# A change to a kernel

A Trainium2 kernel in Tile. Each change is traced through the code before it is run; then its result is given, and at the end why.

## The inputs

From the reference program:

~~~python
D_MODEL = 1024
BATCH = 1
SEQ = 512
DEPTH = 2
D_SSD = D_MODEL
SSD_HEADDIM = 64
SSD_HEADS = D_SSD // SSD_HEADDIM
SSD_GROUPS = 4
SSD_HPG = SSD_HEADS // SSD_GROUPS
D_STATE = 128
SSD_CONV = 4
CHUNK = 128
D_FOX = D_MODEL
FOX_HEADDIM = 64
FOX_HEADS = D_FOX // FOX_HEADDIM
Q_BLOCK = 128
D_MIX = D_SSD + D_FOX
EVEN_SIZES = (D_MIX, D_SSD + 2 * SSD_GROUPS * D_STATE, SSD_HEADS, D_FOX, D_FOX, D_FOX, FOX_HEADS)
EVEN_IN = D_MIX + D_SSD + 2 * SSD_GROUPS * D_STATE + SSD_HEADS + 3 * D_FOX + FOX_HEADS
D_CONV = 2 * D_MODEL
CONV_WIDTH = 31
ODD_IN = 3 * D_CONV
N_EVEN = (DEPTH + 1) // 2
N_ODD = DEPTH // 2
EPS = 1e-6
kernel_name = "hybrid_ssd_fox_conformer_trunk"
_drawn_inputs = setup_inputs
def setup_inputs(seed: int = 0) -> dict:
    key = jax.random.key(seed)
    ks = jax.random.split(key, 20)
    f32 = jnp.float32
    def nrm(k, shape, scale):
        return jax.random.normal(k, shape, f32) * scale
    def gain(k, shape):
        return 1.0 + 0.02 * jax.random.normal(k, shape, f32)
    ne, no = N_EVEN, N_ODD
    x = jax.random.normal(ks[0], (BATCH, SEQ, D_MODEL), f32)
    dt0 = jnp.exp(jax.random.uniform(ks[5], (ne, SSD_HEADS), f32, minval=math.log(1e-3), maxval=math.log(1e-1)))
    e_dt_bias = dt0 + jnp.log(-jnp.expm1(-dt0))
    e_a_log = jnp.log(jax.random.uniform(ks[6], (ne, SSD_HEADS), f32, minval=1.0, maxval=16.0))
    return {
        "x": x,
        "e_norm_pre": gain(ks[1], (ne, D_MODEL)),
        "e_w_in": nrm(ks[2], (ne, D_MODEL, EVEN_IN), D_MODEL ** -0.5),
        "e_conv_w": nrm(ks[3], (ne, SSD_CONV, D_SSD + 2 * SSD_GROUPS * D_STATE), SSD_CONV ** -0.5),
        "e_conv_b": nrm(ks[4], (ne, D_SSD + 2 * SSD_GROUPS * D_STATE), 0.02),
        "e_dt_bias": e_dt_bias,
        "e_a_log": e_a_log,
        "e_d_skip": 1.0 + 0.1 * jax.random.normal(ks[7], (ne, SSD_HEADS), f32),
        "e_fgate_b": jax.random.uniform(ks[8], (ne, FOX_HEADS), f32, minval=1.0, maxval=6.0),
        "e_ssd_norm": gain(ks[9], (ne, D_SSD)),
        "e_w_out": nrm(ks[10], (ne, D_MIX, D_MODEL), D_MIX ** -0.5),
        "e_norm_post": gain(ks[11], (ne, D_MODEL)),
        "o_norm_pre": gain(ks[12], (no, D_MODEL)),
        "o_w_in": nrm(ks[13], (no, D_MODEL, ODD_IN), D_MODEL ** -0.5),
        "o_conv_w": nrm(ks[14], (no, CONV_WIDTH, D_CONV), CONV_WIDTH ** -0.5),
        "o_conv_b": nrm(ks[15], (no, D_CONV), 0.02),
        "o_ln_g": gain(ks[16], (no, D_CONV)),
        "o_ln_b": nrm(ks[17], (no, D_CONV), 0.02),
        "o_w_out": nrm(ks[18], (no, D_CONV, D_MODEL), D_CONV ** -0.5),
        "o_norm_post": gain(ks[19], (no, D_MODEL)),
    }
def setup_inputs(seed=0):
    import zlib
    import numpy as np
    out = dict(_drawn_inputs(seed))
    spreads = {}
    factors = {'e_ssd_norm': 3.458,
     'e_norm_post': 3.323,
     'o_norm_pre': 3.273,
     'o_ln_g': 14.768,
     'o_ln_b': 14.382,
     'o_norm_post': 17.001,
     'o_conv_b': 6.22}
    for name, (base, spread) in spreads.items():
        noise = np.random.default_rng([zlib.crc32(name.encode()), seed]).standard_normal(out[name].shape)
        drawn = base * np.exp(spread * noise) if base else spread * noise
        out[name] = __import__('jax').numpy.asarray(drawn.astype(out[name].dtype))
    for name, factor in factors.items():
        out[name] = (out[name] * factor).astype(out[name].dtype)
    return out
~~~

## The kernel

This version passes the check below. Parts that the changes do not touch are left out, as marked.

~~~python
from contextlib import ExitStack
import concourse.bass as bass
import concourse.tile as tile
from concourse import mybir
from concourse.masks import make_identity
from concourse._compat import with_exitstack
F32 = mybir.dt.float32
F32R = mybir.dt.float32r
BF16 = mybir.dt.bfloat16
AF = mybir.ActivationFunctionType
ALU = mybir.AluOpType
AX = mybir.AxisListType
P = 128
S = 512
D = 1024
NB = S // P
KT = D // P
EPS = 1e-6
NEG = -1e30
C_Z = 0
C_ZF = 1024
C_XS = 2048
C_B = 3072
C_C = 3584
C_DT = 4096
C_Q = 4112
C_K = 5136
C_V = 6160
C_F = 7184
# ... lines 30 to 36 left out
):
    nc = tc.nc
    V, G, A, T = nc.vector, nc.gpsimd, nc.scalar, nc.tensor
    x, out = x[0], out[0]
    e_w_in, e_w_out, o_w_in, o_w_out = e_w_in[0], e_w_out[0], o_w_in[0], o_w_out[0]
    cp = ctx.enter_context(tc.tile_pool(name="const", bufs=1))
    rp = ctx.enter_context(tc.tile_pool(name="raw", bufs=2))
    ep = ctx.enter_context(tc.tile_pool(name="early", bufs=3))
    eh = ctx.enter_context(tc.tile_pool(name="earlyh", bufs=1))
    qp = ctx.enter_context(tc.tile_pool(name="q", bufs=7))
    tp = ctx.enter_context(tc.tile_pool(name="t", bufs=56))
    hp = ctx.enter_context(tc.tile_pool(name="spill", bufs=8, space=bass.MemoryType.DRAM))
    lop = ctx.enter_context(tc.tile_pool(name="los", bufs=64, space=bass.MemoryType.DRAM))
    sp = ctx.enter_context(tc.tile_pool(name="small", bufs=8))
    pp = ctx.enter_context(tc.tile_pool(name="psum", bufs=8, space=bass.MemoryType.PSUM))
    ctx.enter_context(tc.manual_schedule(engines={mybir.EngineType.PE}))
    HP = 601
    LA = 5
    LB = 4
    LC = 2
    NZ = [2, 1]
    GLO = [3, 11]
    uid = [0]
    def nm(s):
        uid[0] += 1
        return f"{s}_{uid[0]}"
    def t2(s, dt=F32):
        return tp.tile([P, S], dt, tag="t", name=nm(s))
    def q8(s, shape, dt=F32R):
        return qp.tile([P] + shape, dt, tag="q", name=nm(s))
    def bank(s):
        return pp.tile([P, S], F32, tag="b", name=nm(s))
    def col(s, n=1, dt=F32, parts=P):
        return sp.tile([parts, n], dt, tag=f"c{n}", name=nm(s))
    def f32(t):
        return t.bitcast(F32)
    last_table = [None]
    def act(*a, **kw):
        if last_table[0] is None:
            i = A.activation(*a, **kw)
        else:
            with tc.issue_after(last_table[0]):
                i = A.activation(*a, **kw)
        last_table[0] = i.ins
        return i
    now = [0.0]
    def mm(o, l, r, start, stop):
        T.matmul(o, l, r, start=start, stop=stop, skip_group_check=True)
        now[0] += max(o.shape[-1] / 2400 + 0.014, 0.11)
    def tr(o, i, e):
        T.transpose(o, i, e)
        now[0] += 0.09
    def mm3(o, lh, ll, rh, rl, start, stop):
        mm(o, lh, rh, start, False)
        mm(o, lh, rl, False, False)
        mm(o, ll, rh, False, stop)
    def tok(b):
        return slice(b * P, (b + 1) * P)
    def split(hi, lo, src, hi_eng, lo_eng):
        hi_eng(hi, src)
        lo_eng.tensor_tensor(lo, src, f32(hi), ALU.subtract)
    def hilo(src, n=S, eng=None, s="hl", cast=None):
        h, l = t2(s + "h", F32R)[:, :n], t2(s + "l", F32R)[:, :n]
        split(h, l, src, cast or A.copy, eng or V)
        return h, l
    def load2(src, eng):
        ts = [t2("x") for _ in range(2)]
        for i in range(2):
            eng.dma_start(ts[i], src[:, i * S : (i + 1) * S])
        return ts
    def spill(t, s):
        d = hp.tile([P, S], F32, tag="h", name=nm(s))
        nc.sync.dma_start(d, t)
        return d
    def unspill(d, s):
        t = t2(s)
        nc.sync.dma_start(t, d)
        return t
    last_load, last_cast = [None], [None]
    def cast(hi, src):
        last_cast[0] = A.copy(hi, src).ins
    def wload(w, r0, nk, c0, n):
        raw = rp.tile([P, 1024], F32, tag="wr", name=nm("wr"))
        last_load[0] = nc.sync.dma_start(raw[:, : nk * n].rearrange("p (k f) -> p k f", k=nk),
                                         w[r0 : r0 + nk * P, c0 : c0 + n].rearrange("(k p) f -> p k f", p=P)).ins
        return raw
    def wtiles(small):
        if small:
            return [[t2("ws", F32R) for _ in range(2)] for _ in range(2)]
        q = q8("w", [2, 1024])
        return [[q[:, 0, :]], [q[:, 1, :]]]
    def lo_load(hl, lo):
        n = 1024 // len(hl[1])
        for i, t in enumerate(hl[1]):
            nc.sync.dma_start(f32(t), lo[:, i * n : (i + 1) * n])
    def wsplit(j):
        _, _, nk, _, n = j.spec
        hl = j.hl if j.lo is not None else wtiles(j.small)
        w = 1024 // len(hl[0])
        for i in range(len(hl[0])):
            src = j.raw[:, i * w : (i + 1) * w]
            if j.lo is not None:
                cast(hl[0][i], src)
            else:
                split(hl[0][i], hl[1][i], src, cast, j.eng)
        m = w // n
        return [lambda k, t=t: t[k // m][:, k % m * n : (k % m + 1) * n] for t in hl]
    def lo_ahead(js):
        def load(j):
            w, r0, nk, c0, n = j.spec
            t = ep.tile([P, 1024], F32, tag="e", name=nm("pre"))
            with tc.issue_after(last_load[0]):
                nc.sync.dma_start(t.rearrange("p (k f) -> p k f", k=nk),
                                  w[r0 : r0 + nk * P, c0 : c0 + n].rearrange("(k p) f -> p k f", p=P))
            return t
        def sub(t):
            h = eh.tile([P, 1024], F32R, tag="eh", name=nm("prh"))
            with tc.issue_after(last_cast[0]):
                A.copy(h, t)
            V.tensor_tensor(t.bitcast(F32R), t, f32(h), ALU.subtract)
        def store(j, t):
            j.lo = lop.tile([P, 1024], F32, tag="lo", name=nm("lo"))
            nc.sync.dma_start(j.lo, t)
# ... lines 160 to 162 left out
                sub(loaded[i - 2])
            if i > 2:
                store(js[i - 3], loaded[i - 3])
            if i < len(js):
                loaded.append(load(js[i]))
            yield
        store(js[-1], loaded[-1])
    jobs = []
    state = dict(loaded=0, split=0, run=0)
    ahead = {}
    class Job:
        def __init__(self, w, r0, nk, c0, n, run, eng=None):
            self.spec, self.run = (w, r0, nk, c0, n), run
            self.lo = None
            jobs.append(self)
            self.eng = eng or (V if len(jobs) % 2 else G)
            self.small = False
            if eng is V and len(jobs) % 16 in GLO:
                self.eng = G
    def load_to(n):
        while state["loaded"] < min(n, len(jobs)):
            j = jobs[state["loaded"]]
            j.raw = wload(*j.spec)
            if j.lo is not None:
                j.hl = wtiles(j.small)
                lo_load(j.hl, j.lo)
            state["loaded"] += 1
    def split_to(n):
        while state["split"] < min(n, len(jobs)):
            load_to(state["split"] + 1)
            j = jobs[state["split"]]
            with tc.high_priority(offset=100):
                j.w = wsplit(j)
            state["split"] += 1
        load_to(n + 1)
    def chunks():
        i = state["run"]
        split_to(i + 1)
        first = True
        for _ in jobs[i].run(*jobs[i].w):
            if first:
                split_to(i + 1 + ahead.get(i, 2))
                first = False
            yield
        state["run"] = i + 1
    early = iter(())
    done = {}
    class Steps:
        def __init__(self):
            self.todo = []
            self.credit = 0.0
            self.until = 0
        def add(self, name, fn, *needs, pe=True):
            self.todo.append((name, fn, needs, pe))
        def at(self, s):
            if any(n not in done for n, _ in s[2]):
                return None
            return max([0.0] + [done[n] + d for n, d in s[2]])
        def go(self, s):
            self.todo.remove(s)
            s[1]()
            done[s[0]] = now[0]
        def step(self):
            while True:
                s = next((s for s in self.todo if self.at(s) is not None and self.at(s) <= now[0]), None)
                if s is None:
                    return False
                self.go(s)
                if s[3]:
                    return True
        def chunk(self):
            left = 8 * (self.until - state["run"])
            self.credit += sum(s[3] for s in self.todo) / max(left, 8)
            while self.credit >= 1.0:
                self.credit = self.credit - 1.0 if self.step() else 0.99
                if self.credit == 0.99:
                    break
        def rest(self):
            while self.todo:
                if not self.step():
                    s = min((s for s in self.todo if self.at(s) is not None), key=self.at)
                    now[0] = max(now[0], self.at(s))
    def run(n, after=None):
        for _ in range(n):
            for c, _ in enumerate(chunks()):
                if after is not None:
                    after()
                i = state["run"]
                if 5 <= i < 13 or 26 <= i:
                    if (8 * i + c) % (16 if i >= JO else 7 if i >= 26 else 8) == 0:
                        next(early, None)
    def rstd_of(ss, n):
        v = col("var", ss.shape[-1])
        V.tensor_scalar(v, ss, 1.0 / n, EPS, ALU.mult, ALU.add)
        r = col("rstd", ss.shape[-1])
        G.tensor_tensor(r, v, mhalf.to_broadcast([P, ss.shape[-1]]), ALU.pow)
        return r
    def sumsq(src, dst=None):
        ss = col("ss") if dst is None else dst
        n = src.shape[-1]
        junk = t2("junk") if n <= S else q8("junk", [D], F32)
        A.activation(junk[:, :n], src, AF.Square, accum_out=ss)
        return ss
    def scaled(dst, xs):
        s2 = col("s2", 2)
        for i, t in enumerate(xs):
            sumsq(t, s2[:, i : i + 1])
        if len(xs) == 2:
            V.tensor_tensor(s2[:, 0:1], s2[:, 0:1], s2[:, 1:2], ALU.add)
        r = rstd_of(s2[:, 0:1], D)
        for t, u in zip(xs, dst):
            V.tensor_scalar(u, t, r, None, ALU.mult)
    def to_uT(uh, ul, half, us, g0):
        for kp in range(KT // 2):
            pb = bank("uT")
            for j in range(2):
                k = 2 * kp + j
                for b in range(2):
                    tr(pb[:, j * 256 + b * P : j * 256 + (b + 1) * P],
                                us[b][k // 4][:, k % 4 * P : (k % 4 + 1) * P], ident)
            for j in range(2):
                k = 2 * kp + j
                sl = slice(half * 256, half * 256 + 256)
                src = pb[:, j * 256 : (j + 1) * 256]
                g = g0[:, k : k + 1]
                A.activation(uh[k][:, sl], src, AF.Copy, scale=g)
                V.scalar_tensor_tensor(ul[k][:, sl], src, g, f32(uh[k])[:, sl], ALU.mult, ALU.subtract)
    xq = [q8("x", [2, D], F32) for _ in range(2)]
    xb = [xq[b // 2][:, b % 2, :] for b in range(NB)]
    v1 = cp.tile([88, P], F32, name="v1")
    v2 = cp.tile([64, P], F32, name="v2")
    nc.sync.dma_start(xb[0], x[tok(0), :])
    A.dma_start(v1[0:8, :], e_norm_pre[0].rearrange("(t p) -> t p", p=P))
    nc.sync.dma_start(xb[1], x[tok(1), :])
    ident = cp.tile([P, P], F32, name="ident")
    make_identity(nc, ident)
    mhalf = cp.tile([P, 1], F32, name="mhalf")
    G.memset(mhalf, -0.5)
    ones = cp.tile([P, P], F32, name="ones")
    G.memset(ones, 1.0)
    mrow = cp.tile([P, P], F32, name="mrow")
    G.memset(mrow, 0.0)
    G.affine_select(out=mrow, in_=mrow, compare_op=ALU.is_ge, fill=NEG, base=0,
                    pattern=[[-1, P]], channel_multiplier=1)
    maskT = cp.tile([P, P], F32, name="maskT")
    G.memset(maskT, 0.0)
    G.affine_select(out=maskT, in_=maskT, compare_op=ALU.is_ge, fill=NEG, base=0,
                    pattern=[[1, P]], channel_multiplier=-1)
    identr = cp.tile([P, P], F32R, name="identr")
    V.tensor_copy(identr, ident)
    identb = cp.tile([P, P], BF16, name="identb")
    V.tensor_copy(identb, ident)
    maskq = cp.tile([P, P], BF16, name="maskq")
    V.tensor_copy(maskq, mrow)
    raw = t2("wdt")
    G.memset(raw[:, : KT * 48], 0.0)
    r3 = raw[:, : KT * 48].rearrange("p (k f) -> p k f", k=KT)
    nc.sync.dma_start(r3[:, :, 0:16], e_w_in[:, C_DT : C_DT + 16].rearrange("(k p) f -> p k f", p=P))
    nc.sync.dma_start(r3[:, :, 32:48], e_w_in[:, C_F : C_F + 16].rearrange("(k p) f -> p k f", p=P))
    c0 = cp.tile([P, 8], F32, name="c0")
    pb = bank("pv")
    tr(pb[:, :8], v1[0:8, :], ident[:8, :8])
    V.tensor_copy(c0, pb[:, :8])
    ROWS = [(e_conv_b[0], 16), (e_ssd_norm[0], 8), (o_norm_pre[0], 8),
            (o_conv_b[0], 16), (o_ln_g[0], 16), (o_ln_b[0], 16)]
    o_cb, o_gssd, o_gpre1, o_cb1, o_lng, o_lnb = 8, 24, 32, 40, 56, 72
    dsk = cp.tile([P, 16], F32, name="dsk")
    bcol = cp.tile([48, 1], F32, name="bcol")
    scol = cp.tile([48, 1], F32, name="scol")
    kcol = cp.tile([48, 1], F32, name="kcol")
    alog = cp.tile([16, 1], F32, name="alog")
    c1 = cp.tile([P, 88], F32, name="c1")
    c2 = cp.tile([P, 64], F32, name="c2")
    cw = cp.tile([P, 496], F32, name="cw")
    def load_columns():
        G.memset(bcol, 0.0)
        G.memset(scol, -1.0)
        G.memset(scol[0:32, :], 1.0)
        G.memset(kcol, -1.0)
        A.dma_start(bcol[0:16, :], e_dt_bias[0].rearrange("(h o) -> h o", o=1))
        A.dma_start(bcol[32:48, :], e_fgate_b[0].rearrange("(h o) -> h o", o=1))
        A.dma_start(alog, e_a_log[0].rearrange("(h o) -> h o", o=1))
        A.dma_start(v2, e_conv_w[0].rearrange("k (t p) -> (k t) p", p=P))
        at = 8
        for src, n in ROWS:
            A.dma_start(v1[at : at + n, :], src.rearrange("(t p) -> t p", p=P))
            at += n
        A.dma_start(dsk, e_d_skip[0].partition_broadcast(P))
    def columns():
        pb = bank("pv")
        tr(pb[:, :88], v1, ident[:88, :88])
        tr(pb[:, 128:192], v2, ident[:64, :64])
        V.tensor_copy(c1, pb[:, :88])
        V.tensor_copy(c2, pb[:, 128:192])
    cvc = {}
    def conv_columns_load():
        v3 = cvc["v"] = t2("v3")
        nc.sync.dma_start(v3[:124, :].rearrange("p (a c) -> p a c", a=4),
                          o_conv_w[0].rearrange("k (t c) -> (k t) c", c=P).rearrange("(a p) c -> p a c", p=124))
    def conv_columns():
        v3 = cvc["v"]
        pb = bank("cw")
        for a in range(4):
            tr(pb[:, a * 124 : (a + 1) * 124], v3[:124, a * P : (a + 1) * P], ident[:124, :124])
        V.tensor_copy(cw, pb[:, :496])
        bm = col("bm")
        V.tensor_reduce(bm, c1[:, o_cb1 : o_cb1 + 16], AX.X, ALU.add)
        pb = bank("bm")
        mm(pb[:, 0:1], ones, bm, True, True)
        bs = col("bs")
        V.tensor_scalar(bs, pb[:, 0:1], -1.0 / 2048, None, ALU.mult)
        V.tensor_scalar(c1[:, o_cb1 : o_cb1 + 16], c1[:, o_cb1 : o_cb1 + 16], bs, None, ALU.add)
    uh = [t2("uh", F32R) for _ in range(KT)]
    ul = [t2("ul", F32R) for _ in range(KT)]
    def fm_chunks(pb, m, wh, wl, uh, ul, sl=slice(0, S)):
        for k in range(KT):
            mm3(pb[:m, sl], wh(k), wl(k), uh[k][:, sl], ul[k][:, sl], k == 0, k == KT - 1)
            yield
    def fm_job(w, c0, evac, uh, ul, eng=None):
        def go(wh, wl):
            pb = bank("m")
            yield from fm_chunks(pb, P, wh, wl, uh, ul)
            evac(pb)
        return Job(w, 0, KT, c0, P, go, eng)
    bcx, zs, yT, oT, vv, qk = {}, {}, {}, {}, {}, {}
    def conv4(pb, ti):
        acc = t2("cv")
        w = [c2[:, k * 16 + ti : k * 16 + ti + 1] for k in range(4)]
        with tc.high_priority(offset=HP):
            A.activation(acc, pb, AF.Identity, bias=c1[:, o_cb + ti : o_cb + ti + 1], scale=w[3])
            for s in range(1, 4):
                V.scalar_tensor_tensor(acc[:, s:], pb[:, : S - s], w[3 - s], acc[:, s:], ALU.mult, ALU.add)
        return acc
    BASE = {"B": (C_B, 8), "C": (C_C, 12), "x": (C_XS, 0)}
    def xbc(kind, i):
        base, t0 = BASE[kind]
        def evac(pb):
            bcx[kind, i] = conv4(pb, t0 + i)
            done[kind, i] = now[0]
        return fm_job(e_w_in, base + i * P, evac, uh, ul)
    def z_ssd(ch):
        pbs = []
        def go(k2, wh, wl):
            if k2 == 0:
                pbs.extend(bank("tm") for _ in range(NB))
            for j in range(2):
                k = 2 * k2 + j
                for b in range(NB):
                    mm(pbs[b], uh[k][:, tok(b)], wh(j), k == 0, False)
                    mm(pbs[b], uh[k][:, tok(b)], wl(j), False, False)
                    mm(pbs[b], ul[k][:, tok(b)], wh(j), False, k == KT - 1)
                    if k == KT - 1:
                        if b == 0:
                            zs[ch] = q8("zs", [NB, S], F32)
                        A.copy(zs[ch][:, b, :], pbs[b])
                        if b == NB - 1:
                            done["z", ch] = now[0]
                    yield
        for k2 in range(KT // 2):
            Job(e_w_in, 2 * k2 * P, 2, C_Z + ch * S, S, lambda wh, wl, k2=k2: go(k2, wh, wl))
    def v_proj(ch):
        pbs = []
        def go(k4, wh, wl):
            if k4 == 0:
                pbs.extend(bank("tm") for _ in range(2))
            for j in range(4):
                k = 4 * k4 + j
                for b in range(NB):
                    o = pbs[b // 2][:, b % 2 * 256 : b % 2 * 256 + 256]
                    mm(o, uh[k][:, tok(b)], wh(j), k == 0 and b % 2 == 0, False)
                    mm(o, uh[k][:, tok(b)], wl(j), False, False)
                    mm(o, ul[k][:, tok(b)], wh(j), False, k == KT - 1)
                    if b % 2 == 1:
                        if k == KT - 1:
                            vv[ch, b // 2] = hilo(pbs[b // 2])
                            done["v", ch] = now[0]
                        yield
        for k4 in range(2):
            Job(e_w_in, 4 * k4 * P, 4, C_V + ch * 256, 256, lambda wh, wl, k4=k4: go(k4, wh, wl))
    def z_fox(j):
        def evac(pb):
            oT[j] = t2("zf")
            A.copy(oT[j], pb)
            done["zf", j] = now[0]
        fm_job(e_w_in, C_ZF + j * P, evac, uh, ul)
    def qk_proj(j):
        def evac_q(pq):
            for s in range(2):
                h = 2 * j + s
                src = slice(64 * s, 64 * s + 64)
                QS, QX = t2("QS", F32R), t2("QX", F32R)
                A.mul(QS[0:64, :], pq[src, :], 0.125)
                V.scalar_tensor_tensor(QS[64:128, :], pq[src, :], 0.125, f32(QS)[0:64, :], ALU.mult, ALU.subtract)
                V.tensor_copy(QX[0:64, :], f32(QS)[0:64, :])
                G.memset(f32(QX)[64:68, :], 1.0)
                nc.sync.dma_start(f32(QX)[66:68, :], f32(chl)[32 + h : 33 + h, :, :])
                qk["q", h] = (QS, QX)
                done["q", h] = now[0]
        def evac_k(pk):
            for s in range(2):
                h = 2 * j + s
                src = slice(64 * s, 64 * s + 64)
                KS, KX = t2("KS", F32R), t2("KX", F32R)
                A.copy(KS[0:64, :], pk[src, :])
                V.tensor_tensor(KX[0:64, :], pk[src, :], f32(KS)[0:64, :], ALU.subtract)
                V.tensor_copy(KS[64:128, :], f32(KS)[0:64, :])
                G.memset(f32(KX)[64:68, :], 1.0)
                nc.sync.dma_start(f32(KX)[64:66, :], f32(chl)[64 + h : 65 + h, :, :])
                qk["k", h] = (KS, KX)
                done["k", h] = now[0]
        fm_job(e_w_in, C_Q + j * P, evac_q, uh, ul)
        fm_job(e_w_in, C_K + j * P, evac_k, uh, ul)
    RES = 6
    leads = []
    def out_proj(w, stages, nk, gpost, resid, done, hooks):
        hl = {}
        at = [0] * len(stages)
        def need(i, k):
            fn = stages[i][0]
            while at[i] < min(k + 1, nk):
                r = fn(at[i])
                if i == len(stages) - 1:
                    hl[at[i]] = r
                at[i] += 1
        def lead_in():
            most = max(lead for _, lead in stages)
            for k in range(most):
                for i, (_, lead) in enumerate(stages):
                    need(i, k + lead - most)
        def step(pb, b, k, wh, wl):
            h, l = hl[k]
            mm(pb, h[:, tok(b)], wh, k == 0, False)
            mm(pb, h[:, tok(b)], wl, False, False)
            mm(pb, l[:, tok(b)], wh, False, k == nk - 1)
        pb0, pb1, o0, s0, last = [], [], [], [], []
        xr = {}
# ... lines 499 to 543 left out
        def finish(b):
            ss = sumsq(pb1[b])
            y1 = [o0[b], t2("y1")]
            V.tensor_tensor(y1[1], pb1[b], gpost[1], ALU.mult)
            V.tensor_tensor(ss, ss, s0[b], ALU.add)
            r = rstd_of(ss, D)
            for f in range(2):
                V.scalar_tensor_tensor(y1[f], y1[f], r, xr[b][f], ALU.mult, ALU.add)
            done(b, y1)
# ... lines 553 to 579 left out
    def resid0(b):
        return load2(x[tok(b), :], nc.sync)
    def done0(b, y1):
        x1.append([spill(t, "x1") for t in y1])
        u = [t2("u") for _ in range(2)]
        scaled(u, y1)
        us1.append(u)
    def start1():
        for k in range(KT):
            uh1[k], ul1[k] = t2("uh1", F32R), t2("ul1", F32R)
        to_uT(uh1, ul1, 0, us1[0:2], c1[:, o_gpre1 : o_gpre1 + 8])
    JO = len(jobs)
# ... lines 592 to 594 left out
    NT = 16
    acc, hs, part, pv, sz = {}, {}, {}, {}, {}
    sums = []
    NPS = [0] * 8
    NPT = [10] * 8
    NPE = [0] * 8
    PACE_DVE = 1.03
    PACE_POOL = 0.45
    LEAD = 8
    MAN1 = False
    NSMALL = 4
    ENG1 = V
    def val_job(j):
        def evac(pb):
            pv[j] = pb
        fm_job(o_w_in, j * P, evac, uh1, ul1, ENG1)
    def gate_job(j):
        def evac(pb):
            glu(j, pv.pop(j), pb)
        fm_job(o_w_in, 2048 + j * P, evac, uh1, ul1, ENG1)
# ... lines 615 to 618 left out
        def product():
            with tc.high_priority(offset=HP):
                hs[j] = t2("h1")
                V.tensor_tensor(hs[j], pv, sg, ALU.mult)
                hs["t", j] = clock[0]
# ... lines 624 to 632 left out
        def evac(pb):
            if j >= 8:
                sz[j] = t2("sz")
            else:
                if j % 4 == 0:
                    sz["q"] = q8("sz", [4, S], F32)
                sz[j] = sz["q"][:, j % 4, :]
            if NT - 1 in hs:
                act(sz[j], pb, AF.Silu)
            else:
                A.copy(sz[j], pb)
        fm_job(o_w_in, 4096 + j * P, evac, uh1, ul1, ENG1)
    def w31(k, j):
        return cw[:, k * 16 + j : k * 16 + j + 1]
    clock = [0]
    later = []
    def defer(n, fn):
        later.append((clock[0] + n, fn))
    def tap_job(j):
        n = NPE[j // 2]
        def diagonals():
            ts = []
            for i in range(n):
                if i % 4 == 0:
                    ts.append(t2("dg"))
                A.activation(ts[-1][:, tok(i % 4)], ident, AF.Copy, scale=w31(30 - i, j))
            return [ts]
        def go(ts):
            a = pacc[j] = bank("acc")
            for i in range(n):
                mm(a[:, i:], ts[i // 4][:, tok(i % 4)], hs[j][:, : S - i], i == 0, i == n - 1)
                yield
            pacc["t", j] = clock[0]
# ... lines 666 to 670 left out
        def prod(i):
            if i < n * len(js):
                j, s = js[i % len(js)], s0 + i // len(js)
                prs[i] = t2("prod")
                A.activation(prs[i][:, s:], hs[j][:, : S - s], AF.Copy, scale=w31(30 - s, j))
# ... lines 676 to 693 left out
    def pool_stream():
        for j in range(NT):
            while j not in hs or clock[0] < hs["t", j] + (3 if j > 1 else 0):
                yield
            yield from pool_adds((j,), 1, NPT[j // 2] - 1, False)
    def take(j):
        while not part.get(j) or clock[0] < part[j][0][1] + 4:
            yield False
        return part[j].pop(0)[0]
    def lane(l):
        for j in range(l, NT, 2):
# ... lines 705 to 719 left out
            else:
# ... lines 721 to 723 left out
                s += 1
            yield True
            for s in range(s, 31):
                V.scalar_tensor_tensor(a[:, s:], h[:, : S - s], w31(30 - s, j), a[:, s:], ALU.mult, ALU.add)
                yield True
            o = acc[j] = t2("cvo")
            if m:
                a2 = yield from take(j)
                V.tensor_tensor(o, a, a2, ALU.add)
                yield True
            defer(2, lambda j=j, a=a: tile_end(j, a))
    def tile_end(j, a):
# ... lines 736 to 756 left out
    def tap():
        for _ in range(2):
            turn[0] ^= 1
            if next(lanes[turn[0]], False):
                return True
        return False
    credit = [0.0, 0.0]
    def tick():
        clock[0] += 1
        while later and later[0][0] <= clock[0]:
            later.pop(0)[1]()
        credit[0] += PACE_DVE
        credit[1] += PACE_POOL
        while credit[0] >= 1:
            credit[0] = credit[0] - 1 if tap() else 0
        while credit[1] >= 1:
            credit[1] -= 1
            next(pool, None)
    zi = 0
    for j in range(NT):
        val_job(j)
        gate_job(j)
        while zi < min(NT, j - LEAD + 2):
            z_job(zi)
            zi += 1
    rest = [j for j in range(NT) if NPE[j // 2]]
    while zi < NT or rest:
        if rest:
            tap_job(rest.pop(0))
        if zi < NT - (NZ[0] + NZ[1] if rest else 0):
            z_job(zi)
            zi += 1
    JO1 = len(jobs)
    st = {}
    def stats1():
        pb = bank("st")
        parts = [tot, sums[-2], sums[-1]]
        for b in range(NB):
            for i in range(2):
                o = pb[:, 4 * i + b : 4 * i + b + 1]
                for n, t in enumerate(parts):
                    mm(o, t[i][:, tok(b)], ones[:, 0:1], n == 0, n == 2)
        mq = st["mq"] = col("mq", 8)
        V.tensor_scalar(mq, pb[:, :8], 1.0 / 2048, None, ALU.mult)
        va = col("va", 4)
        V.tensor_tensor(va, mq[:, :4], mq[:, :4], ALU.mult)
        V.tensor_tensor(va, mq[:, 4:8], va, ALU.subtract)
        V.tensor_scalar(va, va, 0.0, EPS, ALU.max, ALU.add)
        rs = st["r"] = col("rstd4", 4)
        G.tensor_tensor(rs, va, mhalf.to_broadcast([P, 4]), ALU.pow)
        for i, c in enumerate((mq, rs)):
            dm = st["d", i] = t2("dm")
            for b in range(NB):
                V.tensor_scalar(dm[:, tok(b)], ident, c[:, b : b + 1], None, ALU.mult)
    def stats2():
        for i, n in enumerate(("mu", "rs")):
            st[n] = bank(n)
            for b in range(NB):
                mm(st[n][:, tok(b)], ones, st["d", i][:, tok(b)], True, True)
    act1 = {}
    def lnorm(j):
        t = acc.pop(j)
        V.tensor_tensor(t, t, st["mu"], ALU.subtract)
        V.tensor_tensor(t, t, st["rs"], ALU.mult)
        act1[j] = t2("s")
        act(act1[j], t, AF.Silu, bias=c1[:, o_lnb + j : o_lnb + j + 1], scale=c1[:, o_lng + j : o_lng + j + 1])
    def lgate(j):
        G.tensor_tensor(act1[j], act1[j], sz[j], ALU.mult)
    def done1(b, y1):
        for f in range(2):
            nc.sync.dma_start(out[tok(b), f * S : (f + 1) * S], y1[f])
    out_proj(o_w_out, [(lnorm, LA), (lgate, LB), (lambda j: hilo(act1.pop(j)), LC)],
             NT, gpost1, lambda b: [unspill(d, "x1") for d in x1[b]], done1, {})
    split_order = []
    first = [bank("dtf"), bank("m"), bank("m"), bank("m")]
    dh, dl = t2("dh", F32R)[:, : KT * 48], t2("dl", F32R)[:, : KT * 48]
    wdt = [lambda k, t=t: t[:, k * 48 : (k + 1) * 48] for t in (dh, dl)]
    us = [[xb[b][:, :S], xb[b][:, S:]] for b in range(NB)]
    load_to(1)
    for b in range(2):
        scaled([xb[b]], [xb[b]])
    nc.sync.dma_start(xb[2], x[tok(2), :])
    load_to(2)
    nc.sync.dma_start(xb[3], x[tok(3), :])
    split(dh, dl, raw[:, : KT * 48], A.copy, G)
    load_columns()
    to_uT(uh, ul, 0, us[0:2], c0)
    split_to(3)
    ws = [wdt] + [jobs[i].w for i in range(3)]
    def together(js, half):
        gens = [fm_chunks(first[i], P if i else 48, *ws[i], uh, ul, slice(half * 256, half * 256 + 256)) for i in js]
        for _ in zip(*gens):
            pass
        for g in gens:
            for _ in g:
                pass
    together((0, 1), 0)
    for b in range(2, 4):
        scaled([xb[b]], [xb[b]])
    columns()
    to_uT(uh, ul, 1, us[2:4], c0)
    together((2,), 0)
    together((3,), 0)
    together((0, 1), 1)
    together((2,), 1)
    together((3,), 1)
    state["run"] = 3
    pdt = first[0]
    split_to(4)
    def row(s, dt=F32):
        return t2(s, dt)[:48, :]
    v = row("v")
    V.tensor_scalar(v, pdt[:48, :], bcol, scol, ALU.add, ALU.mult)
    ab = row("ab")
    A.activation(ab, v, AF.Abs)
    e = row("e")
    act(e, ab, AF.Exp, scale=-1.0)
    acol = cp.tile([16, 1], F32, name="acol")
    act(acol, alog, AF.Exp)
    V.tensor_scalar(kcol[0:16, :], acol, -1.0, None, ALU.mult)
    u1 = row("u1")
    V.tensor_scalar(u1, e, 1.0, None, ALU.add)
    ln = row("ln")
    act(ln, u1, AF.Ln)
    ru = row("ru")
    V.reciprocal(ru, u1)
    d1 = row("d1")
    V.tensor_scalar(d1, u1, 1.0, None, ALU.subtract)
    V.tensor_tensor(d1, e, d1, ALU.subtract)
    V.tensor_tensor(d1, d1, ru, ALU.mult)
    V.tensor_tensor(ln, ln, d1, ALU.add)
    spl = row("spl")
    V.scalar_tensor_tensor(spl, v, 0.0, ln, ALU.max, ALU.add)
    lnd = row("lnd")
    V.tensor_scalar(lnd[0:16, :], spl[0:16, :], 1e-37, None, ALU.max)
    act(lnd[0:16, :], lnd[0:16, :], AF.Ln)
    da = row("da")
    V.tensor_scalar(da, spl, kcol, None, ALU.mult)
    keep = row("keep")
    G.memset(keep, 1.0)
    G.memset(keep[0:16, :].rearrange("p (c l) -> p c l", l=P)[:, :, 0:1], 0.0)
    cs = row("cs")
    V.tensor_tensor_scan(cs, keep, da, 0.0, ALU.mult, ALU.add)
    chl = cp.tile([80, 2, S], F32R, name="chl")
    csh, csl = chl[:, 0, :], chl[:, 1, :]
    A.copy(csh[0:48, :], cs)
    V.tensor_tensor(csl[0:48, :], cs, f32(csh)[0:48, :], ALU.subtract)
    V.tensor_scalar(chl[64:80], f32(chl)[32:48], -1.0, None, ALU.mult)
    stk = t2("stk")
    G.memset(stk, 0.0)
    V.tensor_tensor(stk[32:48, :], lnd[0:16, :], cs[0:16, :], ALU.subtract)
    ee = row("ee")
    for c in range(NB):
        act(ee[0:16, tok(c)], cs[0:16, tok(c)], AF.Exp, bias=cs[0:16, (c + 1) * P - 1 : (c + 1) * P], scale=-1.0)
    V.tensor_tensor(stk[0:16, :], spl[0:16, :], ee[0:16, :], ALU.mult)
    act(stk[96:112, :], cs[0:16, :], AF.Exp)
    tk = cp.tile([P, NB, P], F32, name="tk")
    cdec = cp.tile([P, 16, NB], F32, name="cdec")
    dg = sp.tile([16, 16, NB], F32, tag="dg", name="dg", bufs=1)
    cse = cs[0:16, :].rearrange("p (c l) -> p c l", l=P)[:, :, P - 1]
    V.tensor_tensor(dg, ident[0:16, 0:16].unsqueeze(2).to_broadcast([16, 16, NB]),
                    cse.unsqueeze(1).to_broadcast([16, 16, NB]), ALU.mult)
    for i, (kind, k) in enumerate((("B", 0), ("C", 0), ("x", 0))):
        bcx[kind, k] = conv4(first[1 + i], BASE[kind][1] + k)
        done[kind, k] = now[0]
    done["dt"] = now[0]
    def decay_chain():
        pb = bank("tk")
        for c in range(NB):
            tr(pb[:, tok(c)], stk[:, tok(c)], ident)
        V.tensor_copy(tk, pb.rearrange("p (c f) -> p c f", c=NB))
        pb = bank("cd")
        mm(pb[:, :64], ones[0:16, :], dg.rearrange("p h c -> p (h c)"), True, True)
        act(cdec.rearrange("p h c -> p (h c)"), pb[:, :64], AF.Exp)
    def v4(t):
        return t.rearrange("p (c h d) -> p c h d", c=2, h=4)
    def h4(t):
        return t.rearrange("p (h d) -> p h d", h=4)
    def q256(t, c):
        return t[c // 2][:, c % 2 * 256 : c % 2 * 256 + 256]
    SG = {}
    def silus(g):
        st = SG[g] = {}
        Bf, Cf = bcx.pop(("B", g)), bcx.pop(("C", g))
        st["x"] = [bcx.pop(("x", 2 * g + i)) for i in range(2)]
        for t in (Bf, Cf, *st["x"]):
            act(t, t, AF.Silu)
        if g < 2:
            act(zs[g], zs[g], AF.Silu)
        st["Bf"] = Bf
        st["B"] = hilo(Bf, eng=G)
        st["C"] = hilo(Cf, eng=G)
    def x_tokens(g, i):
        def hb(q, c0):
            ap = tk[:, c0 : c0 + 2, q * 32 + 4 * g : q * 32 + 4 * g + 4]
            return ap.unsqueeze(3).to_broadcast([P, 2, 4, 64])
        st = SG[g]
        st["hb"] = hb
        pb = bank("xt")
        for j in range(2):
            for f in range(2):
                tr(pb[:, j * 256 + f * P : j * 256 + (f + 1) * P], st["x"][f][:, tok(2 * i + j)], ident)
        with tc.high_priority(offset=HP):
            st.setdefault("xd", []).append(hilo(pb))
            a = t2("xe")
            V.tensor_tensor(v4(a), v4(pb), hb(0, 2 * i), ALU.mult)
            y = t2("y")
            db = dsk[:, 4 * g : 4 * g + 4].unsqueeze(1).unsqueeze(3).to_broadcast([P, 2, 4, 64])
            V.tensor_tensor(v4(y), v4(pb), db, ALU.mult)
        st.setdefault("xe", []).append(hilo(a, eng=G))
        st.setdefault("y", []).append(y)
        if i == 1:
            del st["x"]
    def b_tokens(g):
        Bf = SG[g].pop("Bf")
        pb = bank("Bt")
        for c in range(3):
            tr(pb[:, tok(c)], Bf[:, tok(c)], ident)
        with tc.high_priority(offset=HP):
            SG[g]["Bt"] = hilo(pb[:, :384], 384)
    def cbT(g):
        st = SG[g]
        cb = bank("cb")
        for c in range(NB):
            mm3(cb[:, tok(c)], st["B"][0][:, tok(c)], st["B"][1][:, tok(c)], st["C"][0][:, tok(c)], st["C"][1][:, tok(c)], True, True)
        st["cb"] = t2("cbs")
        with tc.high_priority(offset=HP):
            A.copy(st["cb"], cb)
    def states(g):
        S_ = SG[g]
        st = [bank("st") for _ in range(2)]
        Bth, Btl = S_["Bt"]
        for c in range(3):
            eh, el = [q256([p[i] for p in S_["xe"]], c) for i in range(2)]
            mm3(q256(st, c), Bth[:, tok(c)], Btl[:, tok(c)], eh, el, True, True)
        H, HH, HL = [[t2(n, dt) for _ in range(2)] for n, dt in (("H", F32), ("HH", F32R), ("HL", F32R))]
        for c in range(3):
            h = q256(H, c)
            if c == 0:
                A.copy(h, q256(st, 0))
            else:
                dec = cdec[:, 4 * g : 4 * g + 4, c].unsqueeze(2).to_broadcast([P, 4, 64])
                V.tensor_tensor(h4(h), h4(q256(H, c - 1)), dec, ALU.mult)
                V.tensor_tensor(h, h, q256(st, c), ALU.add)
            if c:
                w = slice(0, 512 if c == 1 else 256)
                split(HH[c // 2][:, w], HL[c // 2][:, w], H[c // 2][:, w], A.copy, V)
        S_["H"] = HH, HL
    def yoff(g):
        st = SG[g]
        y = st["y"]
        Ch, Cl = st["C"]
        HH, HL = st.pop("H")
        yo = [bank("yo") for _ in range(2)]
        for c in range(1, NB):
            mm3(q256(yo, c), Ch[:, tok(c)], Cl[:, tok(c)], q256(HH, c - 1), q256(HL, c - 1), True, True)
        t = t2("yo")
        eb = tk[:, 1, 96 + 4 * g : 96 + 4 * g + 4].unsqueeze(2).to_broadcast([P, 4, 64])
        V.tensor_tensor(h4(t[:, 256:]), h4(yo[0][:, 256:]), eb, ALU.mult)
        V.tensor_tensor(y[0][:, 256:], y[0][:, 256:], t[:, 256:], ALU.add)
        t = t2("yo")
        V.tensor_tensor(v4(t), v4(yo[1]), st["hb"](3, 2), ALU.mult)
        V.tensor_tensor(y[1], y[1], t, ALU.add)
    ms = {}
    def seg(h):
        bc = bank("bc")
        sel = identr[0:16, h : h + 1].to_broadcast([16, P])
        mm(bc, sel, csh[0:16, :], True, False)
        mm(bc, sel, csl[0:16, :], False, True)
        s = t2("seg")
        for c in range(NB):
          with tc.high_priority(offset=HP):
            V.scalar_tensor_tensor(s[:, tok(c)], bc[:, tok(c)], tk[:, c, 32 + h : 33 + h], maskT, ALU.add, ALU.add)
        act(s, s, AF.Exp)
        ms[h] = s
    def mprod(h):
        s = ms[h]
        V.tensor_tensor(s, s, SG[h // 4]["cb"], ALU.mult)
        ms[h] = hilo(s, eng=G)
    def ydiag(h):
        st = SG[h // 4]
        hh = h % 4
        if hh == 0:
            st["yd"] = [bank("yd") for _ in range(2)]
        mh, ml = ms.pop(h)
        for c in range(NB):
            o = q256(st["yd"], c)[:, hh * 64 : hh * 64 + 64]
            xh, xl = [q256([p[i] for p in st["xd"]], c)[:, hh * 64 : hh * 64 + 64] for i in range(2)]
            mm3(o, mh[:, tok(c)], ml[:, tok(c)], xh, xl, True, True)
    def gate(g):
        st = SG[g]
        y, yd = st["y"], st["yd"]
        ss = col("ss", 4)
        for c in range(NB):
            ys = q256(y, c)
            V.tensor_tensor(ys, ys, q256(yd, c), ALU.add)
            V.tensor_tensor(ys, ys, zs[g // 2][:, c, g % 2 * 256 : g % 2 * 256 + 256], ALU.mult)
            sumsq(ys, ss[:, c : c + 1])
        r = rstd_of(ss, 256)
        for c in range(NB):
            V.tensor_scalar(q256(y, c), q256(y, c), r[:, c : c + 1], None, ALU.mult)
    def to_yT(g, f):
        y = SG[g]["y"]
        pb = bank("yT")
        for c in range(NB):
            tr(pb[:, tok(c)], q256(y, c)[:, f * P : (f + 1) * P], ident)
        k = 2 * g + f
        yT[k] = t2("yT")
        with tc.high_priority(offset=HP):
          A.activation(yT[k], pb, AF.Copy, scale=c1[:, o_gssd + k : o_gssd + k + 1])
        if f == 1:
            del SG[g]
    def fox_silus(a):
        for j in range(4 * a, 4 * a + 4):
            act(oT[j], oT[j], AF.Silu)
    def heads(h):
        seg(h)
        mprod(h)
    def ssd(steps):
        add = steps.add
        add("tk", decay_chain, ("dt", 18))
        for g in range(4):
            need = [(("B", g), 1), (("C", g), 1), (("x", 2 * g), 1), (("x", 2 * g + 1), 1)]
            if g < 2:
                need.append((("z", g), 0))
            add(("silu", g), lambda g=g: silus(g), *need, pe=False)
            add(("xt", g, 0), lambda g=g: x_tokens(g, 0), (("silu", g), 9), ("tk", 3))
            add(("xt", g, 1), lambda g=g: x_tokens(g, 1), (("xt", g, 0), 0))
            add(("Bt", g), lambda g=g: b_tokens(g), (("silu", g), 9))
            add(("cb", g), lambda g=g: cbT(g), (("silu", g), 15))
            for h in range(4 * g, 4 * g + 4):
                need = [(("cb", g), 1)]
                if h > 3:
                    need.append((("yd", h - 4), 0))
                add(("seg", h), lambda h=h: heads(h), *need)
                if h % 4 == 0:
                    add(("st", g), lambda g=g: states(g), (("xt", g, 1), 15), (("Bt", g), 5))
                need = [(("seg", h), 15), (("xt", g, 1), 12)]
                if h % 4:
                    need.append((("yd", h - 1), 0))
                elif g:
                    need.append((("gate", g - 1), 3))
                add(("yd", h), lambda h=h: ydiag(h), *need)
                if h % 4 == 1:
                    add(("yo", g), lambda g=g: yoff(g), (("st", g), 15))
            add(("gate", g), lambda g=g: gate(g), (("yd", 4 * g + 3), 0), (("yo", g), 0), (("silu", g // 2), 0), pe=False)
            for f in range(2):
                add(("yT", g, f), lambda g=g, f=f: to_yT(g, f), *([(("yT", g, 0), 0)] if f else [(("gate", g), 15)]))
    def attention(steps):
        pr, ph, pl = {}, {}, {}
        def sa(h, i):
            QS, QX = qk["q", h]
            KS, KX = qk["k", h]
            L = P * (i + 1)
            qs = tok(i)
            ps = bank("s")
            mm(ps[:, :L], QS[:, qs], KS[:, :L], True, False)
            mm(ps[:, :L], QX[0:68, qs], KX[0:68, :L], False, False)
            mm(ps[:, L - P : L], identb, maskq, False, True)
            nmx = col("nmx")
            V.tensor_reduce(nmx, ps[:, :L], AX.X, ALU.max, negate=True)
            p = pr[h, i] = t2("pr")
            rs = col("rs")
            act(p[:, :L], ps[:, :L], AF.Exp, bias=nmx, accum_out=rs)
            ri = col("ri")
            V.reciprocal(ri, rs)
            G.tensor_scalar(p[:, :L], p[:, :L], ri, 1.0, ALU.mult, ALU.mult)
            if i == NB - 1:
                del qk["q", h], qk["k", h]
        def sb(h, i):
            if i == 0:
                ph[h], pl[h] = q8("ph", [NB, S]), q8("pl", [NB, S])
            p = pr.pop((h, i))
            pb = bank("pT")
            for kb in range(i + 1):
                tr(pb[:, tok(kb)], p[:, tok(kb)], ident)
            src = pb.rearrange("p (k q) -> p k q", k=NB)[:, : i + 1, :]
            split(ph[h][:, : i + 1, tok(i)], pl[h][:, : i + 1, tok(i)], src, A.copy, V)
        def sc(h):
            po = bank("o")
            hh, hl = ph.pop(h), pl.pop(h)
            for kb in range(NB):
                vh, vl = vv[h // 4, kb // 2]
                hs = slice(kb % 2 * 256 + h % 4 * 64, kb % 2 * 256 + h % 4 * 64 + 64)
                d = slice(kb * P, S)
                mm3(po[0:64, d], vh[:, hs], vl[:, hs], hh[:, kb, d], hl[:, kb, d], kb == 0, kb == NB - 1)
            rows = slice(64 * (h % 2), 64 * (h % 2) + 64)
            V.tensor_tensor(oT[h // 2][rows, :], oT[h // 2][rows, :], po[0:64, :], ALU.mult)
        add = steps.add
        for h in range(16):
            if h in (0, 8):
                add(("fs", h // 8), lambda a=h // 8: fox_silus(a), (("zf", h // 2 + 3), 1), pe=False)
            for i in range(NB):
                need = [(("q", h), 9), (("k", h), 9)]
                if 4 * h + i >= 6:
                    b = 4 * h + i - 6
                    need.append((("sb", b // 4, b % 4), 0))
                add(("sa", h, i), lambda h=h, i=i: sa(h, i), *need)
            for i in range(NB):
                need = [(("sa", h, i), 8)]
                if i:
                    need.append((("sb", h, i - 1), 0))
                elif h > 1:
                    need.append((("sc", h - 2), 1))
                add(("sb", h, i), lambda h=h, i=i: sb(h, i), *need)
            add(("sc", h), lambda h=h: sc(h), (("sb", h, 3), 6), (("v", h // 4), 5), (("fs", h // 8), 3))
    early = lo_ahead(jobs[J1 : J1 + 48])
    run(1)
    steps = Steps()
# ... lines 1166 to 1176 left out
    for i in range(NSMALL):
        jobs[J1 + i].small = True
        jobs[J1 + i].eng = V if i % 2 else G
    for i in range(8):
# ... lines 1181 to 1210 left out
_INS = ["x", "e_norm_pre", "e_w_in", "e_conv_w", "e_conv_b", "e_dt_bias", "e_a_log", "e_d_skip", "e_fgate_b",
        "e_ssd_norm", "e_w_out", "e_norm_post", "o_norm_pre", "o_w_in", "o_conv_w", "o_conv_b", "o_ln_g",
        "o_ln_b", "o_w_out", "o_norm_post"]
_OUTS = [((1, 512, 1024), "float32")]
def kernel(**inputs):
# ... lines 1216 to 1222 left out
    for name in _INS:
        a = _np.ascontiguousarray(inputs[name])
        arrays[f"in_{name}_dram"] = a
        args.append(nc.dram_tensor(f"in_{name}_dram", a.shape, _mybir.dt.from_np(a.dtype), kind="ExternalInput").ap())
    for i, (shape, dtype) in enumerate(_OUTS):
        dt = _mybir.dt.from_np(_np.dtype(dtype))
        args.append(nc.dram_tensor(f"out_{i}_dram", shape, dt, kind="ExternalOutput").ap())
# ... lines 1230 to 1235 left out
~~~

## The check

Each version is built for the chip and then run in the instruction-level simulator with its race detector on. The run must end, and the outputs must be finite and agree with the reference within bounds. A version can fail by a data race, a semaphore race, a deadlock, NaN or inf, wrong values, a read of memory that it has not written, or a refusal by the build. The simulator fills memory that was never written with NaN and refuses most reads of bytes that still belong to an earlier tile. Tile gives a tile its slot at its first write; tiles of one tag take their slots in the order in which the code first writes them, while other ready work may be reordered; a deadlock over slots is found when the kernel is built.

## Change 1, to the kernel above

~~~diff
--- before.py
+++ after.py
@@ -300,7 +300,7 @@
     G.memset(mhalf, -0.5)
     ones = cp.tile([P, P], F32, name="ones")
     G.memset(ones, 1.0)
-    mrow = cp.tile([P, P], F32, name="mrow")
+    mrow = t2("mrow")[:, :P]
     G.memset(mrow, 0.0)
     G.affine_select(out=mrow, in_=mrow, compare_op=ALU.is_ge, fill=NEG, base=0,
                     pattern=[[-1, P]], channel_multiplier=1)
@@ -308,8 +308,6 @@
     G.memset(maskT, 0.0)
     G.affine_select(out=maskT, in_=maskT, compare_op=ALU.is_ge, fill=NEG, base=0,
                     pattern=[[1, P]], channel_multiplier=-1)
-    identr = cp.tile([P, P], F32R, name="identr")
-    V.tensor_copy(identr, ident)
     identb = cp.tile([P, P], BF16, name="identb")
     V.tensor_copy(identb, ident)
     maskq = cp.tile([P, P], BF16, name="maskq")
@@ -902,6 +900,12 @@
     A.copy(csh[0:48, :], cs)
     V.tensor_tensor(csl[0:48, :], cs, f32(csh)[0:48, :], ALU.subtract)
     V.tensor_scalar(chl[64:80], f32(chl)[32:48], -1.0, None, ALU.mult)
+    cs2 = cp.tile([48, S], F32R, name="cs2")
+    sel2 = cp.tile([48, 16], F32R, name="sel2")
+    G.memset(f32(cs2), 0.0)
+    V.tensor_copy(cs2[0:16, :], f32(csh)[0:16, :])
+    V.tensor_copy(cs2[32:48, :], f32(csl)[0:16, :])
+    V.tensor_tensor(sel2, ident[0:48, 0:16], ident[0:48, 32:48], ALU.add)
     stk = t2("stk")
     G.memset(stk, 0.0)
     V.tensor_tensor(stk[32:48, :], lnd[0:16, :], cs[0:16, :], ALU.subtract)
@@ -1020,9 +1024,7 @@
     ms = {}
     def seg(h):
         bc = bank("bc")
-        sel = identr[0:16, h : h + 1].to_broadcast([16, P])
-        mm(bc, sel, csh[0:16, :], True, False)
-        mm(bc, sel, csl[0:16, :], False, True)
+        mm(bc, sel2[:, h : h + 1].to_broadcast([48, P]), cs2, True, True)
         s = t2("seg")
         for c in range(NB):
           with tc.high_priority(offset=HP):
~~~

### Trace

1. The diff, hunk by hunk.
 - `mrow` moves from a [P, P] const tile to the first 128 columns of a pool `t` tile (56 slots of 2 KiB).
 - `identr` and its `V.tensor_copy` go.
 - Two const tiles are added after `chl`: `cs2` [48, 512] F32R and `sel2` [48, 16] F32R. They are filled by one GpSimd memset, two Vector copies and one Vector add.
 - `seg(h)` replaces two K=16 matmuls into bank `bc` by one K=48 matmul with start and stop both true.

2. `mrow`. The writers are `G.memset(mrow, 0.0)` and `G.affine_select(out=mrow, in_=mrow, ...)`; the printed reader is `V.tensor_copy(maskq, mrow)`. All three use columns 0..127, and the memset covers exactly those. The other 384 columns of the slot are never read under this name, so NaN there stays unseen. The affine pattern `[[-1, P]]` still spans 128 columns.

3. Does holding a `t` slot starve anything? At that point no other `t` tile has been written. After `mrow` come `wdt`, eight `uh`, eight `ul`, `dh` and `dl`, about 20 of 56. The slot is released after the `maskq` copy, which depends only on GpSimd's mask work and waits on no later `t` tile. The slot cycle closes there.

4. Removed names. `identr` was printed only in `seg`, and both its uses are replaced. `mrow` keeps its name. The partly hidden bodies (`out_proj`, `glu`, `lane` and others) are not shown; nothing printed passes either name into them. The semaphores that went with the removed copy are generated by Tile, so no hand-written wait is orphaned.

5. Space, in bytes per partition.
 - Large pools: raw 2×4096 = 8192, early 3×4096 = 12288, earlyh 4096, q 7×8192 = 57344, t 56×2048 = 114688. Sum 196608.
 - Const before, printed tiles: seven of 512 (`v1`, `v2`, `ident`, `ones`, `mrow`, `maskT`, `identr`) = 3584; `identb` and `maskq` 512; `mhalf`, `c0`, `bcol`, `scol`, `kcol`, `alog`, `acol` at 32 each = 224; `dsk` 64; `c1` 352; `c2` 256; `cw` 1984; `chl` 4096; `tk` 2048; `cdec` 256. Sum 13376.
 - Small: tags c1, c2, c4, c8 at 8×32 each = 1024, plus `dg` 256, giving 1280.
 - Before: 211264. The change adds 2048 + 64 and removes 1024, giving 212352.
 - The Trainium skill's SBUF page leaves about 208 KiB = 212992 on trn2, so 640 bytes remain on the printed tiles. Left-out lines may hold small const tiles; that remains a risk of refusal, with no line showing an excess.

6. Who writes `cs2` before it is read? `G.memset(f32(cs2), 0.0)` writes rows 0..47, all 512 columns. Then `cs2[0:16, :]` takes `csh` rows 0..15 and `cs2[32:48, :]` takes `csl` rows 0..15. Rows 16..31 stay 0.0, so no NaN enters the K=48 sum. The memset is on GpSimd and the copies on Vector; the tile dependencies of overlapping bytes give a write-after-write wait, also through the bitcast, which names the same tile.

7. Are the copies' sources ready and exact? `csh[0:48]` is written by `A.copy`, `csl[0:48]` by the Vector subtract just above. Both are already F32R values, so copying their F32 views back into F32R changes nothing. The second copy moves partitions 0..15 to 32..47: one SBUF input, output starting on a quadrant boundary. The existing `V.tensor_copy(KS[64:128, :], f32(KS)[0:64, :])` has that shape. The skill's Vector page warns of hangs from instructions with two SBUF tensor inputs starting in different quadrants; here there is one.

8. `sel2`. The inputs are `ident[0:48, 0:16]` and `ident[0:48, 32:48]`, both starting at partition 0, so that warning does not apply to the add either. Values at column h: row h gives 1+0, row 32+h gives 0+1, every other row 0. For h=0, rows 0 and 32; h=7, rows 7 and 39; h=15, rows 15 and 47. Rows 16..31 would be 1 only in ident columns 16..31, which neither slice takes. All 768 elements are written.

9. The new matmul. lhsT is `sel2[:, h:h+1].to_broadcast([48, P])`, K=48, M=128; rhs is `cs2`, K=48, N=512. The output fills one 2 KiB bank, 128 partitions. Operands start at partition 0 and are both F32R, in SBUF. Is K=48 on one tile position legal? `QX[0:68, qs]` already runs K=68 from partition 0, and nothing ties K to a multiple of 32.

10. Values. The old result was csh[h] by the first matmul, csl[h] added by the second. The new one sums 1·csh[h] + 1·csl[h] + zeros in one pass. Products by 1 and 0 are exact for F32R values, and zeros times finite rows add nothing. Difference: at most the rounding of one fp32 addition. Does anything depend on the second matmul's stop? The readers are the Vector `scalar_tensor_tensor` ops over `bc[:, tok(c)]`, which now depend on the single matmul. `start=True` overwrites, so stale bits of the bank do not enter.

11. F32R bytes from a F32 memset: could the builder object to an operand produced in another dtype? `G.memset(f32(QX)[64:68, :], 1.0)` followed by `QX[0:68, ...]` in `sa` is that same production path, and 0.0 has no low bits to round.

12. Emission order. `mm` adds max(512/2400 + 0.014, 0.11) = 0.227 to `now[0]`, so each `seg` now advances 0.227 less, 3.6 over sixteen heads. `Steps.step` compares against `now[0]`, so some steps may shift by a chunk. Could that close a slot cycle? The needs are still ordered by `done` names: `yd` after `seg`, `seg(h)` after `yd(h-4)`, so at most about four `seg` results are alive. The shift is small against margins of 9 to 18, though the full slot count after it cannot be formed from the printed lines.

13. Weighing. No certain fault was found. Possible ones are a refusal for space if unseen const tiles exceed 640 bytes, then a slot deadlock from the slightly shifted step order. The riskiest new access is the matmul's read of `cs2` rows 16..31, closed by `G.memset(f32(cs2), 0.0)`. The forecast is a pass.

Verdict before the run: it passes the check (chance of passing: 85 in 100).

### Result

The version passed the check.

## Why change 1 passed

A near version was refused by the build:

~~~text
ValueError: Not enough space for pool "small" with 1.25 kb per partition, max_allocated=0 in MemoryType.SB. There was 0.71875 kb per partition left
  Pool allocated at kernel.py:50
  line 1235, in kernel: trunk(tc, *args)
~~~

From that version to this one:

~~~diff
--- before.py
+++ after.py
@@ -301,5 +301,5 @@
     ones = cp.tile([P, P], F32, name="ones")
     G.memset(ones, 1.0)
-    mrow = cp.tile([P, P], F32, name="mrow")
+    mrow = t2("mrow")[:, :P]
     G.memset(mrow, 0.0)
     G.affine_select(out=mrow, in_=mrow, compare_op=ALU.is_ge, fill=NEG, base=0,
@@ -309,6 +309,4 @@
     G.affine_select(out=maskT, in_=maskT, compare_op=ALU.is_ge, fill=NEG, base=0,
                     pattern=[[1, P]], channel_multiplier=-1)
-    identr = cp.tile([P, P], F32R, name="identr")
-    V.tensor_copy(identr, ident)
     identb = cp.tile([P, P], BF16, name="identb")
     V.tensor_copy(identb, ident)
@@ -906,6 +904,6 @@
     sel2 = cp.tile([48, 16], F32R, name="sel2")
     G.memset(f32(cs2), 0.0)
-    V.tensor_copy(f32(cs2)[0:16, :], f32(csh)[0:16, :])
-    V.tensor_copy(f32(cs2)[32:48, :], f32(csl)[0:16, :])
+    V.tensor_copy(cs2[0:16, :], f32(csh)[0:16, :])
+    V.tensor_copy(cs2[32:48, :], f32(csl)[0:16, :])
     V.tensor_tensor(sel2, ident[0:48, 0:16], ident[0:48, 32:48], ALU.add)
     stk = t2("stk")
~~~

The change could most easily have broken on SBUF space, because it adds `cs2` (512 × 4 = 2048 bytes per partition) and `sel2` (64 bytes) to a nearly full layout.

The near version kept both `mrow = cp.tile([P, P], F32, name="mrow")` and `identr = cp.tile([P, P], F32R, name="identr")`, each 512 bytes. Its message says pool "small" needs 1.25 kb with 0.71875 kb left: 1280 against 736 bytes, short by 544. The 1280 agrees with the code: four column tags × 8 × 32 bytes, plus 256 for `dg`.

This version frees 1024 bytes, giving 1760 where 1280 are needed, so 480 remain. One removal alone would give 1248, still 32 short. `mrow = t2("mrow")[:, :P]` takes a slot of an already sized tag, and `identr` has no printed reader left in `seg`.

The rule, that each pool must fit in what the earlier pools leave, comes from the message. The values hold because `G.memset(f32(cs2), 0.0)` fills rows 16..31 and `sel2` selects only rows h and 32+h. The two changed `cs2` copies take no space; whether the near version's f32 views would have been refused later is not run.

On a chip. No chip run of this version is shown, and a pass in the simulator leaves that open.

The trace in hindsight. The forecast was right. Step 5 decided it: its additions recount correctly to 212352, and it named space as the open risk. "640 bytes remain on the printed tiles" follows from the skill's approximate 208 KiB, but the message implies 480 bytes free; the printed lines do not explain the missing 160. Step 12 is false in "margins of 9 to 18": the delays in `ssd` also include 0, 1, 3 and 5. The pass settles both open doubts, the space refusal and a slot deadlock. Steps 4, 5 and 12 rested partly on left-out lines. Step 13 listed a space refusal first among the possible faults, and the near run shows that space was the tight place; its remark on the `cs2` rows ranks accesses only.

To carry over. When a change adds constant tiles to a nearly full SBUF, sum the pools in bytes with their padding and count what the same change frees or moves into already sized slots. When two K=16 matmuls are merged into one of K=48, check that the gap rows are zeroed.
